# A change to a kernel

A Trainium2 kernel in raw Bass. Each change is traced through the code before it is run; then its result is given, and at the end why.

## The inputs

From the reference program:

~~~python
D_MODEL = 1024
BATCH = 1
SEQ = 256
DEPTH = 2
DA_HEADS = 4
DA_HEAD_DIM = 64
DA_WIDTH = DA_HEADS * 2 * DA_HEAD_DIM
CONV_CH = 512
CONV_WIDTH = 31
SB_HEADS = 8
SB_HEAD_DIM = 64
SB_WIDTH = SB_HEADS * SB_HEAD_DIM
N_BRANCH = 3
Q_BLOCK = 128
ROPE_THETA = 10000.0
MAX_POS_OFFSET = 1024
EPS = 1e-6
NEG_INF = -1e30
IN_SIZES = (DA_WIDTH, DA_WIDTH, DA_WIDTH, 2 * CONV_CH, SB_WIDTH, SB_WIDTH, SB_WIDTH, N_BRANCH * D_MODEL)
IN_COLS = sum(IN_SIZES)
IN_SPLITS = tuple(int(v) for v in np.cumsum(IN_SIZES)[:-1])
N_EXPERTS = 64
TOP_K = 8
N_GROUPS = 8
TOPK_GROUPS = 4
EXPERT_FF = 256
SHARED_FF = 256
ROUTED_SCALE = 2.5
EXPERT_BLOCK = 128
CTX_LEN = 256
GRID_W = 64
N_EVEN = (DEPTH + 1) // 2
N_ODD = DEPTH // 2
M_HEADS = 4
M_HEAD_DIM = D_MODEL // M_HEADS
M_WIDTH = M_HEADS * M_HEAD_DIM
M_CHUNK = 128
M_CONV = 3
P_WINDOWS = (2, 4, 8, 16)
P_GROUPS = len(P_WINDOWS)
P_GROUP_DIM = D_MODEL // P_GROUPS
P_WIDTH = P_GROUPS * P_GROUP_DIM
AB_WIDTH = M_WIDTH + P_WIDTH
def setup_inputs(seed=0):
    out = dict(first_inputs(seed))
    for name, value in second_inputs(seed + 1).items():
        if name != "x":
            out[name + "_2"] = value
    return out
def setup_inputs(seed=0):
    import zlib
    import numpy as np
    out = dict(_drawn_inputs(seed))
    spreads = {}
    factors = {'norm_mix_g': 4.078,
     'qn_g': 5.141,
     'kn_g': 6.735,
     'lam_q1': 4.167,
     'lam_k1': 6.063,
     'subln_g': 4.576,
     'b_dw': 5.315,
     'conv_ln_g': 6.273,
     'conv_ln_b': 8.0,
     'b_proj_b': 5.381,
     'g_pre_2': 3.778,
     'g_post_2': 7.163,
     'ab_mnorm_2': 22.421,
     'ab_pool_scale_2': 8.0,
     'c_sink_2': 64.0,
     'lam_q2': 2.858}
    for name, (base, spread) in spreads.items():
        noise = np.random.default_rng([zlib.crc32(name.encode()), seed]).standard_normal(out[name].shape)
        drawn = base * np.exp(spread * noise) if base else spread * noise
        out[name] = __import__('jax').numpy.asarray(drawn.astype(out[name].dtype))
    for name, factor in factors.items():
        out[name] = (out[name] * factor).astype(out[name].dtype)
    return out
~~~

## The kernel

This version passes the check below. Parts that the changes do not touch are left out, as marked.

~~~python
import math
from contextlib import ExitStack
import numpy as np
import concourse.bass as bass
# ... lines 5 to 10 stand in the diff
P = 128
D = 1024
# ... lines 13 to 16 left out
LAYERS = 2
EXPERTS = 64
# ... lines 19 to 24 stand in the diff
LAM_INIT = [0.8 - 0.6 * math.exp(-0.3 * l) for l in range(LAYERS)]
PAUSE = "pause"
CONST_COLS = {}
def make_consts():
    p = np.arange(P)
    cols = []
    at = [0]
    def add(name, a):
        a = np.asarray(a, np.float32).reshape(P, -1)
        CONST_COLS[name] = (at[0], a.shape[1])
        at[0] += a.shape[1]
        cols.append(a)
# ... lines 37 to 55 left out
    before = np.where(p[:, None] < p[None, :], 0.0, NEG)
    add("before", np.concatenate([before, np.zeros((P, P)), before], 1))
    add("tri_f", np.where(p[:, None] <= p[None, :], 0.0, NEG))
    add("tri_b", np.where(p[:, None] >= p[None, :], 0.0, NEG))
# ... lines 60 to 65 stand in the diff
    t = np.arange(256)
    band = []
# ... lines 68 to 83 left out
class Signal:
    def __init__(self, sem, name, table, ps):
        self.sem, self.name, self.table, self.ps, self.n = sem, name, table, ps, 0
    def __call__(self, *key, ps=None):
        self.n += 1
        if key:
            assert key not in self.table, key
            self.table[key] = (self.sem, self.n)
            self.ps[key] = ps
        return self.sem, 1
    def also(self, *key):
        assert key not in self.table, key
        self.table[key] = (self.sem, self.n)
    def all(self):
        return self.sem, self.n
class Kit:
    def __init__(self, nc, ctx, I, consts, out):
        self.nc, self.ctx, self.I, self.consts, self.out = nc, ctx, I, consts, out
        self.te, self.ac, self.ve, self.gp, self.sp = nc.tensor, nc.scalar, nc.vector, nc.gpsimd, nc.sync
        self.ev, self.ps = {}, {}
        self.pe = Signal(self.sem("matmul_done"), "pe", self.ev, self.ps)
        self.act = Signal(self.sem("act_done"), "act", self.ev, self.ps)
        self.dve = Signal(self.sem("dve_done"), "dve", self.ev, self.ps)
        self.pool = Signal(self.sem("pool_done"), "pool", self.ev, self.ps)
# ... lines 108 to 113 stand in the diff
    def sem(self, name):
        return self.ctx.enter_context(self.nc.semaphore(name))
    def sb(self, name, shape):
        return self.ctx.enter_context(self.nc.sbuf_tensor(name, shape, F32))
    def bank(self, *until, only=None):
        if only is None:
            only = self.rot[self.turn % len(self.rot)]
            self.turn += 1
        for key in self.until[only]:
            sem, value = yield key
            if self.te_seen.get(sem.name, 0) < value:
                self.te.wait_ge(sem, value)
                self.te_seen[sem.name] = value
        self.until[only] = until
        return self.banks[only]
# ... lines 129 to 134 left out
        if self.over or (self.need is not None and self.need not in K.ev):
# ... lines 136 to 142 left out
def run(K, programs, lasting=()):
    programs = [Program(g) for g in programs]
    moved = True
    while moved:
        moved = False
        for p in (*programs, *lasting):
            moved = p.go(K) or moved
    stuck = [p.need for p in programs if not p.over]
    assert not stuck, (stuck, [p.need for p in lasting])
def step(stream):
    got = None
    while True:
        try:
            key = stream.send(got)
# ... lines 157 to 162 left out
    for _ in range(n):
        yield PAUSE
def meet(K, eng, own, name, wait=True):
    K.ev[("end", name, own.name)] = own.all()
    if wait:
        for other in ("pe", "act", "dve", "pool"):
            sem, value = yield ("end", name, other)
            if value > 0 and not (other == "pe" and own.name == "pe"):
                eng.wait_ge(sem, value)
def products(te, o, pairs, first=True, last=True, lax=False):
    for i, (l, r) in enumerate(pairs):
        ins = te.matmul(o, l, r, start=(first and i == 0), stop=(last and i == len(pairs) - 1), skip_group_check=lax)
    return ins
class Arena:
    def __init__(self, K, at=0):
        self.K, self.at = K, at
    def __call__(self, *shape):
        n = int(np.prod(shape))
        a = self.K.ar[:, self.at:self.at + n]
        self.at += n
        assert self.at <= AR_COLS, self.at
        if len(shape) == 2:
            a = a.rearrange("p (a b) -> p a b", a=shape[0])
        if len(shape) == 3:
            a = a.rearrange("p (a b c) -> p a b c", a=shape[0], b=shape[1])
        return a
def memory(K):
    nc, ctx = K.nc, K.ctx
    K.cst = K.sb("cst", [P, K.consts.shape[1]])
    K.ring_t = K.sb("ring", [P, UNITS * UNIT])
    K.xT = K.sb("xT", [P, 8, 512])
    K.hT = K.sb("hT", [P, 4096])
    K.par = K.sb("par", [P, 928])
    K.ar = K.sb("ar", [P, AR_COLS])
    K.banks = [ctx.enter_context(nc.psum_tensor(f"ps{i}", [P, 512], F32)) for i in range(8)]
    K.wdw = [K.sb(f"wdw{l}", [P, 124]) for l in range(LAYERS)]
    K.pmisc = K.sb("pmisc", [P, P])
    K.cosT, K.sinT = K.sb("cosT", [P, 256]), K.sb("sinT", [P, 256])
    K.landed = [K.sem(f"ring_landed{i}") for i in range(UNITS + 1)]
    K.s_more = [[K.sem(f"more_landed{l}{i}") for i in range(2)] for l in range(LAYERS)]
    K.more = [[Signal(K.sem(f"more_{n}{l}"), n, K.ev, K.ps) for n in ("pe", "act", "dve")] for l in range(LAYERS)]
    K.h = K.hT[:, 0:2048].rearrange("p (k t) -> p k t", k=8)
    K.merged = K.hT[:, 2048:4096].rearrange("p (k t) -> p k t", k=8)
    K.ident, K.ones = C(K, "ident"), C(K, "ones")
    at = [0]
# ... lines 208 to 212 left out
    K.craw = col(24).rearrange("p (c k) -> p c k", c=3)
    K.cact = col(24).rearrange("p (c k) -> p c k", c=3)
    K.bmod = [col(48).rearrange("p (j k) -> p j k", j=6) for _ in range(LAYERS)]
    K.bmod2 = [col(24).rearrange("p (j k) -> p j k", j=3) for _ in range(2)]
    K.gmix, K.gffn, K.bprb, K.gpre, K.gpost = [[col(8) for _ in range(2)] for _ in range(5)]
    K.brow = [col(64) for _ in range(LAYERS)]
    K.bgate, K.sink = col(4), col(16)
    K.mods = [col(48).rearrange("p (c j k) -> p c j k", c=1, j=6) for _ in range(LAYERS)]
    K.mods2 = [col(48).rearrange("p (c j k) -> p c j k", c=2, j=3) for _ in range(2)]
    K.neglam, K.sublnS = [[col(1) for _ in range(LAYERS)] for _ in range(2)]
    K.lams, K.lexp = col(4), col(4)
    K.amix, K.affn = [[col(8) for _ in range(LAYERS)] for _ in range(2)]
    K.sc2, K.gt2 = [[col(16).rearrange("p (s k) -> p s k", s=2) for _ in range(2)] for _ in range(2)]
    K.e_x, K.t_x = [[col(MORE) for _ in range(LAYERS)] for _ in range(2)]
    K.e_int = [col(MORE).bitcast(I32) for _ in range(LAYERS)]
    K.n_int = [col(1).bitcast(I32) for _ in range(LAYERS)]
def C(K, name):
    o, n = CONST_COLS[name]
    return K.cst[:, o:o + n]
def k_major(flat, n, k=8):
    return flat[:, 0:k * n].rearrange("p (k n) -> p k n", k=k)
def ring_plan(K):
    I = K.I
# ... lines 236 to 248 left out
    def down(l, e, w2):
# ... lines 250 to 293 left out
    K.loads = []
    for key, units, parts in K.items:
# ... lines 296 to 298 left out
        K.flat[key] = K.ring_t[:, pos * UNIT:(pos + units) * UNIT]
        K.loads.append((key, [x[2] for x in under], [(dst(K.flat[key]), src) for dst, src in parts]))
        pos += units
def sp_program(K):
    sp, landed = K.sp, K.landed
    counts = [0] * len(landed)
    for n, (key, under, parts) in enumerate(K.loads):
# ... lines 306 to 310 left out
        for dst, src in parts:
# ... lines 312 to 319 left out
    arena = Arena(K)
    K.rows, K.lamrow, K.posi = arena(3, P), arena(8, 64), arena(256)
    K.rt0 = arena(1024)
    K.posf, K.ang, K.rn, K.wrap = [arena(256) for _ in range(4)]
    K.xin = K.hT[:, 0:2048].rearrange("p (i d) -> p i d", i=2)
    K.cin = K.hT[:, 2048:4096].rearrange("p (i d) -> p i d", i=2)
    I = K.I
    K.misc, at = [], 0
    K.misc_rows = []
# ... lines 329 to 346 left out
    K.n_rows = at
    K.PM = {k: K.pmisc[:, o:o + n] for k, o, n in K.misc}
def act_params(K):
    ac, I = K.ac, K.I
    def by_feature(v):
        return v.rearrange("(p k) -> p k", k=8)
    def load(dst, src, slow=False):
        K.ac.dma_start(dst, src, allow_slow_non_contiguous=slow).then_inc(K.s_par, 16)
# ... lines 355 to 363 left out
        for dst, n in ((K.gmix, "norm_mix_g"), (K.gffn, "norm_ffn_g"), (K.bprb, "b_proj_b")):
# ... lines 365 to 370 left out
        for dst, n in ((K.gpre, "g_pre_2"), (K.gpost, "g_post_2")):
# ... lines 372 to 377 left out
    for dst, src in K.misc_rows:
        load(dst, src)
def pe_modulation(K, name, l, conds, parts, only=None):
    te, n = K.te, len(conds)
# ... lines 382 to 404 left out
    ac, rt = K.ac, K.rt[name, l]
# ... lines 406 to 416 left out
def dve_modulation(K, name, l, conds, parts, bias, dst, params=False):
    ve, n = K.ve, len(conds)
# ... lines 419 to 433 left out
    te = K.te
# ... lines 435 to 437 left out
    for _ in range(3):
# ... lines 439 to 459 left out
    ac = K.ac
# ... lines 461 to 463 left out
    for _ in range(3):
# ... lines 465 to 483 left out
    ve, own = K.ve, K.dve.all
    mod = dve_modulation(K, "mod", 0, [0], 6, K.bmod[0], K.mods[0], params=True)
    for _ in range(3):
# ... lines 487 to 532 left out
    ac = K.ac
    for k in range(0, 8, 2):
        for key in before(k):
# ... lines 536 to 540 left out
    ac.activation(r, r, ACT.Exp, scale=-0.5).then_inc(*K.act("rstd", tag))
# ... lines 542 to 552 left out
        ins = K.te.matmul(b[:, 0:n], K.ones, sq[:, k, :], start=(k == 0), stop=(k == 7))
    ins.then_inc(*K.pe("norm_sum", tag, ps=b))
def dve_norm(K, tag, c0, n, h, scale, r):
    ve = K.ve
# ... lines 557 to 564 left out
def layer_memory(K):
    arena = Arena(K)
    K.sq8, K.r1 = arena(8, 256), arena(256)
    arena = Arena(K)
    K.qR, K.kR = arena(4, 256), arena(4, 256)
    K.va, K.vc = arena(2, 512), arena(2, 512)
    K.hpad, K.acc = arena(4, 286), arena(4, 256)
    K.qc, K.kc = K.merged[:, 0:4, :], K.merged[:, 4:8, :]
    keep = arena.at
    K.q_raw, K.q_sq, K.q_t1, K.q_r = [[arena(2, 256) for _ in range(2)] for _ in range(4)]
    arena = Arena(K, keep)
    K.oa, K.oc = arena(4, 256), arena(4, 256)
    K.diff = [dict(s=arena(2, 256), a=arena(256), st=arena(8), at=arena(3, P), o=arena(256), r=arena(256))
              for _ in range(2)]
    K.stick_z, K.stick_e = [[arena(384) for _ in range(2)] for _ in range(2)]
    K.lnm, K.lnr = arena(256), arena(256)
    K.rt1 = arena(1024)
    K.ob = K.hpad[:, :, 0:256]
    K.rt = {("mod", 0): K.rt0, ("mod", 1): K.rt1, ("mod2", 0): K.rt1, ("mod2", 1): K.rt1}
    arena = Arena(K)
    K.f_y, K.sg = [arena(256) for _ in range(3)], arena(8, 256)
# ... lines 586 to 701 left out
def dve_projections(K, l):
# ... lines 703 to 719 left out
    for it in range(4):
        turned, pr = (K.qR, K.kR)[it // 2], it % 2
# ... lines 722 to 741 left out
def pool_projections(K, l):
    gp = K.gp
# ... lines 744 to 984 left out
def dve_branches(K, l):
    bias = (lambda name, q: K.bmod[q]) if l == 0 else (lambda name, q: K.bmod2[q])
    dst = (lambda name, q: K.mods[q]) if l == 0 else (lambda name, q: K.mods2[q])
    K.ve.wait_ge(*K.dve.all())
# ... lines 989 to 991 left out
def pe_merge(K, l):
# ... lines 993 to 995 left out
    for br, o in enumerate((K.oa, K.ob, K.oc)):
# ... lines 997 to 1005 left out
        for key in ready[br]:
            te.wait_ge(*(yield key))
# ... lines 1008 to 1059 left out
def pool_merge(K, l):
    K.ev["end", ("branches", l), "pool"] = K.pool.all()
    yield from ()
def moe_memory(K):
# ... lines 1064 to 1083 stand in the diff
        at[0] += n
        return room[:, at[0] - n:at[0]]
# ... lines 1086 to 1090 left out
def pe_moe_start(K, l):
# ... lines 1092 to 1122 left out
    products(te, b[0:64, 128:129], [(K.rep[:, i, :], K.ones[:, 0:1])
                                    for i in range(2)]).then_inc(*K.pe("ranks", l, ps=b))
# ... lines 1125 to 1137 stand in the diff
    ac = K.ac
    yield from act_norm(K, ("ffn", l), 256, 256, K.h, [K.mods[l][:, 0, 3, :]], K.sq8, K.r1,
# ... lines 1140 to 1146 left out
    for i in range(2):
        for q in range(2):
            ac.wait_ge(*(yield ("h_turned", l, i, q)))
            ac.activation(K.hx[:, i, q * 512:(q + 1) * 512], K.ps["h_turned", l, i, q][:, :],
                          ACT.Copy).then_inc(*K.act("hx", l, i, q))
def dve_moe_start(K, l):
    ve, own = K.ve, K.dve.all
    yield from dve_norm(K, ("ffn", l), 256, 256, K.h, [K.affn[l]], K.r1)
    sc, bi, mk, posm, rep = K.sc, K.bi, K.mk, K.posm, K.rep
    s8, gs, rank, cmp1, cmp2, top8, den = K.s8, K.gs8, K.rank, K.cmp1, K.cmp2, K.top8, K.den
    ve.wait_ge(*own())
    ve.wait_ge(*(yield ("scores", l)))
    ve.tensor_tensor(bi, sc, K.brow[l].unsqueeze(1).to_broadcast([P, 2, 64]), ALU.add).then_inc(*K.dve())
# ... lines 1160 to 1163 left out
    ve.tensor_tensor(gs.rearrange("p i g -> p (i g)"), s8[:, :, 0], s8[:, :, 1], ALU.add).then_inc(*K.dve())
    tri8 = C(K, "tri8").rearrange("p (a b) -> p a b", a=8)
    for i in range(2):
# ... lines 1167 to 1172 left out
        ve.tensor_tensor(cmp2[:, i], gb, ga, ALU.is_equal).then_inc(*K.dve())
# ... lines 1174 to 1178 left out
        ve.tensor_reduce(rank[:, i, :], cmp1[:, i], AX, ALU.add).then_inc(*K.dve())
        ve.wait_ge(*own())
        ve.tensor_scalar(gs[:, i, :], rank[:, i, :], 3.5, None, ALU.is_lt).then_inc(*K.dve())
        ve.wait_ge(*own())
        ve.tensor_tensor(mv, bv, ga, ALU.mult).then_inc(*K.dve())
        ve.tensor_scalar(rank[:, i, :], gs[:, i, :], 1.0, 1.0e30, ALU.subtract, ALU.mult).then_inc(*K.dve())
        ve.wait_ge(*own())
        ve.tensor_tensor(mv, mv, rank[:, i, :].unsqueeze(2).to_broadcast([P, 8, 8]), ALU.add).then_inc(*K.dve())
        ve.wait_ge(*own())
        ve.max(top8[:, i, :], mk[:, i, :]).then_inc(*K.dve())
        ve.wait_ge(*own())
        ve.match_replace(rep[:, i, :], top8[:, i, :], mk[:, i, :], -3.0e38).then_inc(*K.dve())
        ve.wait_ge(*own())
        ve.tensor_tensor(rep[:, i, :], mk[:, i, :], rep[:, i, :], ALU.not_equal).then_inc(*K.dve())
    ve.wait_ge(*own())
    ve.tensor_tensor(mk, rep, sc, ALU.mult).then_inc(*K.dve())
    ve.wait_ge(*own())
    ve.tensor_reduce(den, mk, AX, ALU.add).then_inc(*K.dve())
    ve.wait_ge(*own())
    ve.tensor_scalar(den, den, 1e-20, None, ALU.add).then_inc(*K.dve())
    ve.wait_ge(*own())
    ve.reciprocal(den, den).then_inc(*K.dve())
# ... lines 1201 to 1206 stand in the diff
                         ALU.mult).then_inc(*K.dve("shared_g", l, j))
    ve.tensor_tensor(K.below, K.ones, C(K, "from_s"), ALU.subtract).then_inc(*K.dve("chosen", l))
    ve.wait_ge(*(yield ("ranks", l)))
    ps = K.ps["ranks", l]
    ve.scalar_tensor_tensor(posm, ps[:, 0:128].rearrange("p (i e) -> p i e", i=2), 1.0, rep, ALU.add,
                            ALU.mult).then_inc(*K.dve())
    ve.wait_ge(*own())
# ... lines 1214 to 1229 stand in the diff
    b = yield from K.bank(("g", l, p))
    for q in range(2):
# ... lines 1232 to 1240 left out
    for kk in range(8):
        for u in range(2):
            ins = te.matmul(b[BOTH[u], :], K.x_b[:, kk, BOTH[u]], w[u][:, :, kk, :], start=(kk == 0), stop=(kk == 7))
    ins.then_inc(*K.pe("up", l, p, ps=b))
    for u in range(2):
# ... lines 1246 to 1258 stand in the diff
    w = []
    for u in range(2):
        if p < PAIRS:
            te.wait_ge(*(yield ("ring", "down", l, 2 * p + u)))
            w.append(k_major(K.flat["down", l, 2 * p + u], D, 2))
        else:
            w.append(k_major(K.wbuf[u][1], D, 2))
    for q in range(2):
# ... lines 1267 to 1269 left out
        for j in range(2):
            for u in range(2):
                ins = te.matmul(b[BOTH[u], :], K.t_b[:, j * P + u * SLOTS:j * P + (u + 1) * SLOTS],
                                w[u][:, j, q * 512:(q + 1) * 512], start=(j == 0), stop=(j == 1))
        ins.then_inc(*K.pe("down", l, p, q, ps=b))
    for u in range(2):
# ... lines 1276 to 1287 stand in the diff
    b = yield from K.bank(("listed_sums", l), only=4)
    te.wait_ge(*(yield ("list_nb", l)))
    by_e = K.nb[0:64, 0:1].to_broadcast([64, P])
    products(te, b[:, 0:64], [(by_e, K.below[0:64, 0:64])])
# ... lines 1292 to 1298 stand in the diff
            yield from pe_scatter(K, l, p - 1)
        yield from pe_turn(K, l, p)
# ... lines 1301 to 1307 stand in the diff
    K.until = [(("res", l, 7),) for _ in range(8)]
def act_experts(K, l):
    ac = K.ac
    def gathered(p):
        ac.wait_ge(*(yield ("x_ps", l, p, 0)))
        if p > 0:
            ac.wait_ge(*(yield ("up", l, p - 1)))
        ac.activation(K.x_b[:, 0:4, :], K.ps["x_ps", l, p, 0][:, :].rearrange("p (k s) -> p k s", k=4),
                      ACT.Copy).then_inc(*K.act("x", l, p, 0))
    yield from gathered(0)
    for p in range(PAIRS + 1):
# ... lines 1319 to 1321 left out
        ac.activation(K.u_b, K.ps["up", l, p][:, 0:256], ACT.Silu).then_inc(*K.act("silu", l, p))
        if p < PAIRS:
            yield from gathered(p + 1)
        ac.wait_ge(*(yield ("down", l, p, 0)))
        if p > 0:
# ... lines 1327 to 1369 stand in the diff
    e_x, t_x = K.e_x[l], K.t_x[l]
# ... lines 1371 to 1376 left out
    ve.tensor_tensor(K.upto[0:64, :], K.below[0:64, 0:64], K.ident[0:64, 0:64], ALU.add).then_inc(*K.dve("list_nb", l))
# ... lines 1378 to 1381 left out
    ve.tensor_tensor(nrow, se[:, 1, :], se[:, 0, :], ALU.subtract).then_inc(*K.dve())
    ve.tensor_copy(K.n_int[l], se[:, 1, 63:64]).then_inc(*K.dve())
    ve.tensor_scalar(none, iota[:, 0:MORE], se[:, 1, 63:64], 1.0e6, ALU.is_ge, ALU.mult).then_inc(*K.dve())
    yield PAUSE
    ve.tensor_tensor(over, se[:, 1, :].unsqueeze(1).to_broadcast([P, MORE, 64]),
                     iota[:, 0:MORE].unsqueeze(2).to_broadcast([P, MORE, 64]), ALU.is_le).then_inc(*K.dve())
    yield PAUSE
    ve.wait_ge(*own())
    ve.tensor_reduce(e_x, over, AX, ALU.add).then_inc(*K.dve())
    yield PAUSE
    ve.wait_ge(*own())
    ve.tensor_tensor(over, over, nrow.unsqueeze(1).to_broadcast([P, MORE, 64]), ALU.mult).then_inc(*K.dve())
    yield PAUSE
    ve.wait_ge(*own())
    ve.tensor_reduce(t_x, over, AX, ALU.add).then_inc(*K.dve())
    ve.wait_ge(*own())
    ve.tensor_tensor(t_x, iota[:, 0:MORE], t_x, ALU.subtract).then_inc(*K.dve())
    ve.wait_ge(*own())
    ve.tensor_scalar(t_x, t_x, 1.0, float(SLOTS), ALU.add, ALU.mult).then_inc(*K.dve())
    ve.wait_ge(*own())
    ve.tensor_tensor(t_x, t_x, none, ALU.add).then_inc(*K.dve())
    ve.tensor_scalar(e_x, e_x, float(EXPERTS - 1), None, ALU.min).then_inc(*K.dve())
    ve.wait_ge(*own())
    ve.tensor_copy(K.e_int[l], e_x).then_inc(*K.dve("listed", l))
    ve.wait_ge(*own())
    yield PAUSE
def dve_experts(K, l):
    ve = K.ve
    def gathered(p):
        ve.wait_ge(*(yield ("x_ps", l, p, 1)))
        if p > 0:
# ... lines 1413 to 1420 stand in the diff
        ve.wait_ge(*(yield ("silu", l, p)))
# ... lines 1422 to 1439 stand in the diff
    a, b = K.wbuf[x % 2]
    for dst, n, k in ((a[:, 0, :], "w1", 8), (a[:, 1, :], "w3", 8), (b, "w2", 2)):
        src = K.I[n][l][bass.ds(e, 1), :, :].rearrange("a (p k) f -> p (a k f)", k=k)
        sp.dma_start(dst, src).then_inc(K.s_more[l][x % 2], 16)
# ... lines 1444 to 1448 left out
def more_blocks(K, l):
    for sig in (K.pe, K.act, K.dve):
        K.sp.wait_ge(*sig.all())
    total = K.nc.values_load(K.n_int[l][0:1, 0:1], min_val=0, max_val=MORE)
# ... lines 1453 to 1459 stand in the diff
                    if eng is not K.te or sig is not pe:
                        eng.wait_ge(*sig.all())
# ... lines 1462 to 1465 left out
    chain(1)
# ... lines 1467 to 1487 stand in the diff
        te.wait_ge(*landed[q])
    for kk in range(8):
        for u in range(2):
            w13 = K.wbuf[u][0].rearrange("p m (k f) -> p m k f", k=8)
            ins = te.matmul(g1[BOTH[u], :], K.x_b[:, kk, BOTH[u]], w13[:, :, kk, :], start=(kk == 0), stop=(kk == 7))
# ... lines 1493 to 1501 stand in the diff
        for j in range(2):
            for u in range(2):
                w2 = k_major(K.wbuf[u][1], D, 2)
                ins = te.matmul(bank[BOTH[u], :], K.t_b[:, j * P + u * SLOTS:j * P + (u + 1) * SLOTS],
                                w2[:, j, q * 512:(q + 1) * 512], start=(j == 0), stop=(j == 1))
# ... lines 1507 to 1515 stand in the diff
    g0, g1, o0, o1 = K.banks[4:8]
    ac.wait_ge(*(yield ("b_x_ps", l, x, 0)))
    ac.activation(K.x_b[:, 0:4, :], g0[:, :].rearrange("p (k s) -> p k s", k=4), ACT.Copy).then_inc(*act("b_x", l, x, 0))
    ac.wait_ge(*(yield ("b_up", l, x)))
    ac.activation(K.u_b, g1[:, 0:256], ACT.Silu).then_inc(*act("b_silu", l, x))
    ac.wait_ge(*(yield ("b_down", l, x, 0)))
    ac.activation(K.o_b[:, 0:512], o0[:, :], ACT.Copy).then_inc(*act("b_o", l, x, 0))
# ... lines 1523 to 1545 stand in the diff
    K.sq8b, K.r1b = arena(8, 512), arena(512)
    arena = Arena(K)
# ... lines 1548 to 1556 left out
    keep = arena.at
# ... lines 1558 to 1581 left out
def dve_scales2(K, l):
# ... lines 1583 to 1586 left out
    K.ve.wait_ge(*K.dve.all())
# ... lines 1588 to 1611 left out
def act_scan(K):
# ... lines 1613 to 1615 left out
    ac.activation(K.g16[0:16, :], K.ps["g16_ps",][0:16, :], ACT.Copy).then_inc(*K.act("g16"))
# ... lines 1617 to 1622 left out
    for d in range(2):
        if d == 1:
            ac.wait_ge(*(yield ("scan_turned", 0)))
        ac.wait_ge(*K.act.all())
# ... lines 1627 to 2006 left out
def pool_heads(K):
    gp = K.gp
# ... lines 2009 to 2011 left out
def pe_project_norm(K, tag, n, pairs, sq):
# ... lines 2013 to 2016 left out
    for k in range(8):
        b = yield from K.bank(("pn_y", tag, k))
        products(te, b[:, 0:n], pairs(k)).then_inc(*K.pe("pn_ps", tag, k, ps=b))
        if k > 0:
            te.wait_ge(*(yield ("pn_sq", tag, k - 1)))
            te.matmul(tot[:, 0:n], K.ones, sq[(k - 1) % 2], start=(k == 1), stop=False,
                      skip_group_check=True).then_inc(*K.pe("pn_add", tag, k - 1))
    te.wait_ge(*(yield ("pn_sq", tag, 7)))
    te.matmul(tot[:, 0:n], K.ones, sq[1], start=False, stop=True,
              skip_group_check=True).then_inc(*K.pe("pn_add", tag, 7, ps=tot))
# ... lines 2027 to 2073 left out
def pe_attention_start(K):
    te, h = K.te, K.h2
    hx = h[:, :, 256:512]
# ... lines 2077 to 2144 left out
def pe_gate_z(K):
    te, hx = K.te, K.h2[:, :, 256:512]
# ... lines 2147 to 2281 left out
def dve_attention(K):
# ... lines 2283 to 2285 left out
    for i in range(2):
        for k0 in (0, 4):
            ve.wait_ge(*(yield ("out_turned", i, k0)))
            dst = K.xo[:, i, :].rearrange("p (d k) -> p k d", k=8)[:, k0:k0 + 4, :]
# ... lines 2290 to 2317 left out
    yield from meet(K, K.ve, K.dve, ("experts", l))
def pool_layer(K, l):
# ... lines 2320 to 2325 stand in the diff
    yield from pe_heads(K)
    yield from pe_about(K)
# ... lines 2328 to 2347 left out
def build(nc, I, consts, out):
    with ExitStack() as ctx:
# ... lines 2350 to 2357 left out
        loads = Program(sp_program(K))
        run(K, [pe_start(K), act_start(K), dve_start(K)], [loads])
# ... lines 2360 to 2366 stand in the diff
w_proj_a w_dw b_dw conv_ln_g conv_ln_b w_proj_b b_proj_b w_proj_c w_out w_router b_router w1 w3 w2 ws1 ws3 ws2
c_2 ctx_2 c_ctx_2 w_mod_2 b_mod_2 g_pre_2 g_post_2 ab_w_in_2 ab_b_gate_2 ab_conv_2 ab_mnorm_2 ab_pool_w_2
# ... lines 2369 to 2385 left out
~~~

## The check

Each version is built for the chip and then run in the instruction-level simulator with its race detector on. The run must end, and the outputs must be finite and agree with the reference within bounds. A version can fail by a data race, a semaphore race, a deadlock, NaN or inf, wrong values, a read of memory that it has not written, or a refusal by the build. The simulator fills memory that was never written with NaN and refuses most reads of bytes that still belong to an earlier tile.

## Change 1, to the kernel above

~~~diff
--- before.py
+++ after.py
@@ -5,6 +5,7 @@
 from concourse import mybir
 F32 = mybir.dt.float32
 I32 = mybir.dt.int32
+U32 = mybir.dt.uint32
 ALU = mybir.AluOpType
 ACT = mybir.ActivationFunctionType
 AX = mybir.AxisListType.X
@@ -19,6 +20,7 @@
 PAIRS = EXPERTS // 2
 SLOTS = 64
 MORE = 32
+NO_TOKEN = 4096.0
 LN_EXP = "natural_log_exp_and_others"
 AR_COLS = 15976
 BOTH = (slice(0, SLOTS), slice(SLOTS, P))
@@ -60,6 +62,8 @@
     inv = (np.float32(10000.0) ** (-np.arange(0, 64, 2, dtype=np.float32) / np.float32(64))).astype(np.float32)
     add("inv", inv[p % 32][:, None])
     add("iota", np.broadcast_to(np.arange(64)[None, :], (P, 64)))
+    add("token", p[:, None] + np.array([[0.0, P]]) - NO_TOKEN)
+    add("token_row", np.broadcast_to((np.arange(256) - NO_TOKEN)[None, :], (P, 256)))
     add("eps", np.full((P, 1), EPS))
     a8 = np.arange(8)
     add("tri8", np.broadcast_to((a8[None, :] < a8[:, None]).astype(np.float32).reshape(1, 64), (P, 64)))
@@ -89,7 +93,8 @@
         if key:
             assert key not in self.table, key
             self.table[key] = (self.sem, self.n)
-            self.ps[key] = ps
+            if ps is not None:
+                self.ps[key] = ps
         return self.sem, 1
     def also(self, *key):
         assert key not in self.table, key
@@ -108,6 +113,7 @@
         self.s_c, self.s_x = self.sem("cond_landed"), self.sem("x_landed")
         self.s_par, self.s_out = self.sem("params_landed"), self.sem("out_written")
         self.n_par = 0
+        self.n_gather = [0, 0]
         self.until = [() for _ in range(8)]
         self.rot, self.turn, self.te_seen = list(range(8)), 0, {}
         self.items, self.flat = [], {}
@@ -1064,20 +1070,28 @@
     arena = Arena(K)
     K.mk, K.posm = arena(2, 64), arena(2, 64)
     K.count, K.below = arena(1), arena(P)
+    K.tok_w = arena(2, 64, 2)
+    K.slot, K.slot_row = arena(PAIRS + 1, 2), arena(PAIRS + 1).bitcast(U32)
     keep = arena.at
     K.sc, K.bi, K.rep = arena(2, 64), arena(2, 64), arena(2, 64)
     K.s8, K.gs8, K.rank = arena(16, 8), arena(2, 8), arena(2, 8)
     K.cmp1, K.cmp2 = arena(2, 8, 8), arena(2, 8, 8)
     K.top8, K.den = arena(2, 8), arena(2)
+    arena = Arena(K, keep + 1024)
+    K.f_s, K.wT = [arena(2, P) for _ in range(2)], [arena(256) for _ in range(2)]
+    K.u_b, K.g_b, K.o_b, K.t_b = arena(256), arena(256), arena(1024), arena(256)
+    K.more_one, K.more_at, K.more_tok_w = arena(2, 64), arena(2, 2), arena(2, 2, 2)
+    K.more_pick = arena(2, 2, 2 * 64)
+    K.wbuf = [[arena(2, 2048), arena(2048)], [arena(2, 2048), K.hT[:, 0:2048]]]
     arena = Arena(K, keep)
-    K.f_s, K.f_w = [arena(2, P) for _ in range(2)], [arena(2, P) for _ in range(2)]
-    K.x_b, K.u_b, K.g_b, K.o_b, K.t_b = arena(8, P), arena(256), arena(256), arena(1024), arena(512)
-    K.more_one, K.more_at = arena(2, 64), None
-    K.more_pick = arena(2, 2, 2 * 64)
-    K.more_at = arena(2, 4)
-    K.wbuf = [[arena(2, 2048), arena(2048)], [arena(2, 2048), K.hT[:, 0:2048]]]
+    K.x_b = arena(8, P)
     K.gs, K.ss = [K.ar[:, n:n + 512].rearrange("p (j t) -> p j t", j=2) for n in (AR_COLS - 1024, AR_COLS - 512)]
     K.hx = K.hT[:, 2048:4096].rearrange("p (i d) -> p i d", i=2)
+    K.x_g = [K.hT[:, 2048:3072], K.hT[:, 3072:4096]]
+    K.y_s = K.hT[:, 0:2048].rearrange("p (i d) -> p i d", i=2)
+    K.hx_rows = K.nc.dram_tensor("hx_rows", (256, D), F32).ap()
+    K.s_hx, K.s_gather = K.sem("hx_rows_kept"), [K.sem(f"gathered{i}") for i in range(2)]
+    K.s_beyond = [K.sem(f"beyond_gathered{l}") for l in range(LAYERS)]
     room = K.wbuf[0][0].rearrange("p a n -> p (a n)")
     at = [0]
     def take(n):
@@ -1125,13 +1139,12 @@
     w2 = k_major(K.flat["down", l, EXPERTS], D, 2)
     te.wait_ge(*(yield ("ring", "down", l, EXPERTS)))
     te.wait_ge(*(yield ("shared_g", l, 1)))
-    for k in range(8):
-        if k % 2 == 0:
-            yb = yield from K.bank(only=k // 2)
-        o = yb[:, (k % 2) * 256:(k % 2) * 256 + 256]
+    for n in range(4):
+        i, q = divmod(n, 2)
+        yb = yield from K.bank(only=n)
         for j in range(2):
-            ins = te.matmul(o, w2[:, j, k::8], K.gs[:, j, :], start=(j == 0 and k % 2 == 0), stop=False,
-                            skip_group_check=True)
+            ins = te.matmul(yb[:, :], K.gs[:, j, i * P:(i + 1) * P], w2[:, j, q * 512:(q + 1) * 512], start=(j == 0),
+                            stop=False, skip_group_check=True)
     ins.then_inc(*K.pe("shared_down", l))
     K.pe.also("used", "down", l, EXPERTS)
 def act_moe_start(K, l):
@@ -1201,6 +1214,9 @@
     ve.wait_ge(*own())
     for i in range(2):
         ve.tensor_scalar(mk[:, i, :], mk[:, i, :], den[:, i:i + 1], 2.5, ALU.mult, ALU.mult).then_inc(*K.dve())
+        ve.tensor_copy(K.tok_w[:, i, :, 0], C(K, "token")[:, i:i + 1].to_broadcast([P, 64])).then_inc(*K.dve())
+    ve.wait_ge(*own())
+    ve.tensor_copy(K.tok_w[:, :, :, 1], mk).then_inc(*K.dve())
     for j in range(2):
         ve.wait_ge(*(yield ("shared_silu", l, j)))
         ve.tensor_tensor(K.gs[:, j, :], K.ss[:, j, :], K.ps["shared_up", l, j][:, 256:512],
@@ -1214,16 +1230,24 @@
     ve.tensor_scalar(posm, posm, -1.0, None, ALU.add).then_inc(*K.dve("places", l))
     ve.tensor_copy(K.count[0:64, :], ps[0:64, 128:129]).then_inc(*K.dve("count", l))
     ve.wait_ge(*own())
-def pe_gather(K, l, p):
+def pe_slots(K, l, p, b, at):
     te, s = K.te, K.f_s[p % 2]
+    te.wait_ge(*(yield ("select", l, p)))
+    for u in range(2):
+        for i in range(2):
+            r = K.tok_w[:, i, 2 * p + u, :] if p < PAIRS else K.more_tok_w[:, u, i, :]
+            ins = te.matmul(b[BOTH[u], at:at + 2], s[:, i, BOTH[u]], r, start=(i == 0), stop=(i == 1))
+    K.ps["slot_ps", l, p] = b[:, at:at + 2]
+    return ins
+def pe_gathered(K, l, p):
+    te = K.te
     for q in range(2):
         b = yield from K.bank(("x", l, p, q))
         if q == 0:
-            te.wait_ge(*(yield ("select", l, p)))
+            te.wait_ge(*(yield ("gathered", l, p)))
         for k in range(4):
             c = (4 * q + k) * P
-            for i in range(2):
-                ins = te.matmul(b[:, k * P:(k + 1) * P], K.hx[:, i, c:c + P], s[:, i, :], start=(i == 0), stop=(i == 1))
+            ins = te.transpose(b[:, k * P:(k + 1) * P], K.x_g[p % 2][:, c:c + P], K.ident)
         ins.then_inc(*K.pe("x_ps", l, p, q, ps=b))
 def pe_up(K, l, p):
     te = K.te
@@ -1246,14 +1270,16 @@
         if p < PAIRS:
             K.pe.also("used", "up", l, 2 * p + u)
 def pe_turn(K, l, p):
-    te, w = K.te, K.f_w[p % 2]
-    b = yield from K.bank(("t", l, p))
+    te = K.te
+    b = yield from K.bank(*([("t", l, p), ("slot", l, p + 2)] if p + 2 <= PAIRS else [("t", l, p)]))
+    if p + 2 <= PAIRS:
+        yield from pe_slots(K, l, p + 2, b, 256)
     te.wait_ge(*(yield ("g", l, p)))
     for j in range(2):
-        te.transpose(b[:, j * P:(j + 1) * P], K.g_b[:, j::2], K.ident)
-    for i in range(2):
-        ins = te.transpose(b[:, 256 + i * P:256 + (i + 1) * P], w[:, i, :], K.ident)
+        ins = te.transpose(b[:, j * P:(j + 1) * P], K.g_b[:, j::2], K.ident)
     ins.then_inc(*K.pe("turned", l, p, ps=b))
+    if p + 2 <= PAIRS:
+        K.pe.also("slot_ps", l, p + 2)
 def pe_down(K, l, p):
     te = K.te
     w = []
@@ -1276,12 +1302,13 @@
         if p < PAIRS:
             K.pe.also("used", "down", l, 2 * p + u)
 def pe_scatter(K, l, p):
-    te, yb = K.te, K.banks[0:4]
+    te = K.te
+    te.wait_ge(*(yield ("w_turned", l, p)))
     for q in range(2):
         te.wait_ge(*(yield ("o", l, p, q)))
-    for k in range(8):
-        ins = te.matmul(yb[k // 2][:, (k % 2) * 256:(k % 2) * 256 + 256], K.o_b[:, k::8], K.t_b[:, 256:512], start=False,
-                        stop=False, skip_group_check=True)
+        for i in range(2):
+            ins = te.matmul(K.banks[2 * i + q][:, :], K.wT[p % 2][:, i * P:(i + 1) * P], K.o_b[:, q * 512:(q + 1) * 512],
+                            start=False, stop=False, skip_group_check=True)
     ins.then_inc(*K.pe("scattered", l, p))
 def pe_listing(K, l):
     te = K.te
@@ -1292,7 +1319,12 @@
     products(te, b[:, 64:128], [(by_e, K.upto[0:64, :])]).then_inc(*K.pe("list_sums", l, ps=b))
 def pe_experts(K, l):
     K.rot, K.turn = [4, 5, 6, 7], 0
-    yield from pe_gather(K, l, 0)
+    b = yield from K.bank(("slot", l, 0), ("slot", l, 1))
+    for p in range(2):
+        ins = yield from pe_slots(K, l, p, b, 2 * p)
+    ins.then_inc(*K.pe("slot_ps", l, 0))
+    K.pe.also("slot_ps", l, 1)
+    yield from pe_gathered(K, l, 0)
     for p in range(PAIRS + 1):
         yield from pe_up(K, l, p)
         if p > 0:
@@ -1301,7 +1333,7 @@
         if p == 4:
             yield from pe_listing(K, l)
         if p < PAIRS:
-            yield from pe_gather(K, l, p + 1)
+            yield from pe_gathered(K, l, p + 1)
         yield from pe_down(K, l, p)
     yield from pe_scatter(K, l, PAIRS)
     K.rot, K.turn = list(range(8)), 0
@@ -1327,43 +1359,49 @@
             ac.wait_ge(*(yield ("scattered", l, p - 1)))
         ac.activation(K.o_b[:, 0:512], K.ps["down", l, p, 0][:, :], ACT.Copy).then_inc(*K.act("o", l, p, 0))
 def dve_select(K, l, p):
-    ve, s, w = K.ve, K.f_s[p % 2], K.f_w[p % 2]
+    ve, s = K.ve, K.f_s[p % 2]
     iota = C(K, "iota")
     if p >= 2:
-        ve.wait_ge(*(yield ("x_ps", l, p - 2, 1)))
-        ve.wait_ge(*(yield ("turned", l, p - 2)))
+        ve.wait_ge(*(yield ("slot_ps", l, p - 2)))
     if p == PAIRS:
-        choose(K, K.dve, (K.posm, K.mk, K.e_x[l], K.t_x[l]), 0, s, w, K.more_one,
-               K.more_pick.rearrange("p b a (i e) -> p b a i e", i=2), K.more_at)
-        K.dve.also("select", l, p)
-        return
-    for u in range(2):
-        e = 2 * p + u
-        for i in range(2):
-            at = K.posm[:, i, e:e + 1]
-            ins = ve.tensor_scalar(s[:, i, BOTH[u]], iota, at, None, ALU.is_equal).then_inc(*K.dve())
-            ve.tensor_scalar(w[:, i, BOTH[u]], iota, at, K.mk[:, i, e:e + 1], ALU.is_equal,
-                             ALU.mult).then_inc(*K.dve())
+        choose(K, K.dve, (K.posm, K.mk, K.e_x[l], K.t_x[l]), 0, s)
+    else:
+        for u in range(2):
+            for i in range(2):
+                ve.tensor_scalar(s[:, i, BOTH[u]], iota, K.posm[:, i, 2 * p + u:2 * p + u + 1], None,
+                                 ALU.is_equal).then_inc(*K.dve())
     K.dve.also("select", l, p)
-def choose(K, dve, lists, x0, s, w, one, pick, at):
+def slot_rows(K, dve, p, ps):
+    K.ve.tensor_copy(K.slot[:, p, :], ps).then_inc(*dve())
+    return K.ve.tensor_scalar(K.slot_row[:, p:p + 1], ps[:, 0:1], NO_TOKEN, None, ALU.add).then_inc(*dve())
+def dve_slots(K, l, p):
+    K.ve.wait_ge(*(yield ("slot_ps", l, p)))
+    slot_rows(K, K.dve, p, K.ps["slot_ps", l, p])
+    K.dve.also("slot", l, p)
+def weights_turned(K, dve, p, w):
+    K.ve.wait_ge(*dve.all())
+    K.ve.tensor_scalar(w, C(K, "token_row"), K.slot[:, p, 0:1], K.slot[:, p, 1:2], ALU.is_equal, ALU.mult).then_inc(*dve())
+def choose(K, dve, lists, x0, s):
     ve, iota = K.ve, C(K, "iota")
+    one, at = K.more_one, K.more_at
+    pick = K.more_pick.rearrange("p b a (i e) -> p b a i e", i=2)
     posm, mk, e_x, t_x = lists
     for b in range(2):
         x, n = x0 + b, slice(b * SLOTS, (b + 1) * SLOTS)
         ve.tensor_scalar(one[:, b], iota, e_x[:, x:x + 1], None, ALU.is_equal).then_inc(*dve())
+        ve.tensor_copy(K.more_tok_w[:, b, :, 0], C(K, "token")).then_inc(*dve())
         for a, src in enumerate((posm, mk)):
             ve.wait_ge(*dve.all())
             ve.tensor_tensor(pick[:, b, a], src, one[:, b].unsqueeze(1).to_broadcast([P, 2, 64]),
                              ALU.mult).then_inc(*dve())
             ve.wait_ge(*dve.all())
-            ve.tensor_reduce(at[:, b, 2 * a:2 * a + 2], pick[:, b, a], AX, ALU.add).then_inc(*dve())
+            dst = at[:, b, :] if a == 0 else K.more_tok_w[:, b, :, 1]
+            ve.tensor_reduce(dst, pick[:, b, a], AX, ALU.add).then_inc(*dve())
         ve.wait_ge(*dve.all())
-        ve.tensor_scalar(at[:, b, 0:2], at[:, b, 0:2], t_x[:, x:x + 1], None, ALU.subtract).then_inc(*dve())
+        ve.tensor_scalar(at[:, b, :], at[:, b, :], t_x[:, x:x + 1], None, ALU.subtract).then_inc(*dve())
         ve.wait_ge(*dve.all())
         for i in range(2):
             ve.tensor_scalar(s[:, i, n], iota, at[:, b, i:i + 1], None, ALU.is_equal).then_inc(*dve())
-            ve.tensor_scalar(w[:, i, n], iota, at[:, b, i:i + 1], at[:, b, 2 + i:3 + i], ALU.is_equal,
-                             ALU.mult).then_inc(*dve())
 def dve_listing(K, l):
     ve, own, iota = K.ve, K.dve.all, C(K, "iota")
     nb, t1, se, none, nrow, over = K.nb, K.t1, K.se, K.none, K.nrow, K.over
@@ -1413,8 +1451,11 @@
             ve.wait_ge(*(yield ("up", l, p - 1)))
         ve.tensor_copy(K.x_b[:, 4:8, :], K.ps["x_ps", l, p, 1][:, :].rearrange("p (k s) -> p k s",
                                                                                k=4)).then_inc(*K.dve("x", l, p, 1))
-    ve.wait_ge(*(yield ("hx", l, 1, 1)))
-    yield from dve_select(K, l, 0)
+    for p in range(2):
+        yield from dve_select(K, l, p)
+    for p in range(2):
+        yield from dve_slots(K, l, p)
+    yield from dve_select(K, l, 2)
     yield from gathered(0)
     listing = dve_listing(K, l)
     for p in range(PAIRS + 1):
@@ -1422,18 +1463,43 @@
         if p > 0:
             ve.wait_ge(*(yield ("turned", l, p - 1)))
         ve.tensor_tensor(K.g_b, K.u_b, K.ps["up", l, p][:, 256:512], ALU.mult).then_inc(*K.dve("g", l, p))
-        if p < PAIRS:
-            yield from dve_select(K, l, p + 1)
+        if p >= 2:
+            ve.wait_ge(*(yield ("scattered", l, p - 2)))
+        weights_turned(K, K.dve, p, K.wT[p % 2])
+        K.dve.also("w_turned", l, p)
         ve.wait_ge(*(yield ("turned", l, p)))
         if p > 0:
-            ve.wait_ge(*(yield ("scattered", l, p - 1)))
-        ve.tensor_copy(K.t_b, K.ps["turned", l, p][:, :]).then_inc(*K.dve("t", l, p))
+            ve.wait_ge(*(yield ("down", l, p - 1, 1)))
+        ve.tensor_copy(K.t_b, K.ps["turned", l, p][:, 0:256]).then_inc(*K.dve("t", l, p))
+        if p + 2 <= PAIRS:
+            yield from dve_slots(K, l, p + 2)
         if 4 <= p < 10:
             yield from step(listing)
+        if p + 3 <= PAIRS:
+            yield from dve_select(K, l, p + 3)
         if p < PAIRS:
             yield from gathered(p + 1)
         ve.wait_ge(*(yield ("down", l, p, 1)))
+        if p > 0:
+            ve.wait_ge(*(yield ("scattered", l, p - 1)))
         ve.tensor_copy(K.o_b[:, 512:1024], K.ps["down", l, p, 1][:, :]).then_inc(*K.dve("o", l, p, 1))
+def pool_experts(K, l):
+    gp = K.gp
+    for i in range(2):
+        for q in range(2):
+            gp.wait_ge(*(yield ("hx", l, i, q)))
+    gp.dma_start(K.hx_rows.rearrange("(i p) d -> p i d", i=2), K.hx).then_inc(K.s_hx, 16)
+    gp.wait_ge(K.s_hx, 16 * (l + 1))
+    for p in range(PAIRS + 1):
+        gp.wait_ge(*(yield ("slot", l, p)))
+        if p >= 2:
+            gp.wait_ge(*(yield ("x_ps", l, p - 2, 1)))
+        fetch_rows(K, p, K.x_g[p % 2]).then_inc(K.s_gather[p % 2], 16)
+        K.n_gather[p % 2] += 16
+        K.ev["gathered", l, p] = (K.s_gather[p % 2], K.n_gather[p % 2])
+def fetch_rows(K, p, dst):
+    return K.gp.indirect_dma_start(dst, None, K.hx_rows, bass.IndirectOffsetOnAxis(ap=K.slot_row[:, p:p + 1], axis=0),
+                                   bounds_check=255, oob_is_err=False)
 def sp_load_more(K, l, x):
     sp, e_int = K.sp, K.e_int[l]
     e = sp.value_load(e_int[0:1, x:x + 1], min_val=0, max_val=EXPERTS - 1)
@@ -1453,7 +1519,7 @@
     def chain(q):
         with K.nc.If(total > 2 * q):
             landed = [sp_load_more(K, l, x) for x in (2 * q, 2 * q + 1)]
-            run(K, [pe_beyond(K, l, 2 * q, landed), act_beyond(K, l, 2 * q), dve_beyond(K, l, 2 * q)])
+            run(K, [pe_beyond(K, l, 2 * q, landed), act_beyond(K, l, 2 * q), dve_beyond(K, l, 2 * q), pool_beyond(K, l, 2 * q)])
             pe, act, dve = K.more[l]
             for eng, own in ((K.te, None), (K.ac, act), (K.ve, dve), (K.gp, None), (K.sp, None)):
                 for sig in (pe, act, dve):
@@ -1467,21 +1533,20 @@
     for eng in (K.te, K.ac, K.ve, K.gp, K.sp):
         for x in range(2):
             eng.wait_ge(*K.ev["more_w", l, x])
-def beyond_tiles(K):
-    pick = K.o_b[:, 0:512].rearrange("p (b a i e) -> p b a i e", b=2, a=2, i=2)
-    one = K.f_s[1].rearrange("p i n -> p (i n)")[:, 0:P].rearrange("p (b n) -> p b n", b=2)
-    at = K.f_w[1][:, 0, 0:8].rearrange("p (b n) -> p b n", b=2)
-    return K.f_s[0], K.f_w[0], one, pick, at
 def pe_beyond(K, l, x, landed):
-    te, pe = K.te, K.more[l][0]
-    s, w = beyond_tiles(K)[0:2]
+    te, pe, s = K.te, K.more[l][0], K.f_s[0]
     g0, g1, o0, o1 = K.banks[4:8]
     te.wait_ge(*(yield ("b_select", l, x)))
+    for u in range(2):
+        for i in range(2):
+            ins = te.matmul(g0[BOTH[u], 0:2], s[:, i, BOTH[u]], K.more_tok_w[:, u, i, :], start=(i == 0), stop=(i == 1))
+    ins.then_inc(*pe("b_slot_ps", l, x))
+    te.wait_ge(*(yield ("b_slot", l, x)))
+    te.wait_ge(*(yield ("b_gathered", l, x)))
     for q, b in enumerate((g0, o0)):
         for k in range(4):
             c = (4 * q + k) * P
-            for i in range(2):
-                ins = te.matmul(b[:, k * P:(k + 1) * P], K.hx[:, i, c:c + P], s[:, i, :], start=(i == 0), stop=(i == 1))
+            ins = te.transpose(b[:, k * P:(k + 1) * P], K.x_g[0][:, c:c + P], K.ident)
         ins.then_inc(*pe("b_x_ps", l, x, q))
     for q in range(2):
         te.wait_ge(*(yield ("b_x", l, x, q)))
@@ -1493,9 +1558,7 @@
     ins.then_inc(*pe("b_up", l, x))
     te.wait_ge(*(yield ("b_g", l, x)))
     for j in range(2):
-        te.transpose(g0[:, j * P:(j + 1) * P], K.g_b[:, j::2], K.ident)
-    for i in range(2):
-        ins = te.transpose(g0[:, 256 + i * P:256 + (i + 1) * P], w[:, i, :], K.ident)
+        ins = te.transpose(g0[:, j * P:(j + 1) * P], K.g_b[:, j::2], K.ident)
     ins.then_inc(*pe("b_turned", l, x))
     te.wait_ge(*(yield ("b_t", l, x)))
     for q, bank in enumerate((o0, o1)):
@@ -1507,9 +1570,9 @@
         ins.then_inc(*pe("b_down", l, x, q))
     for q in range(2):
         te.wait_ge(*(yield ("b_o", l, x, q)))
-    for k in range(8):
-        ins = te.matmul(K.banks[k // 2][:, (k % 2) * 256:(k % 2) * 256 + 256], K.o_b[:, k::8], K.t_b[:, 256:512],
-                        start=False, stop=False, skip_group_check=True)
+        for i in range(2):
+            ins = te.matmul(K.banks[2 * i + q][:, :], K.wT[0][:, i * P:(i + 1) * P], K.o_b[:, q * 512:(q + 1) * 512],
+                            start=False, stop=False, skip_group_check=True)
     ins.then_inc(*pe("b_scattered", l, x))
 def act_beyond(K, l, x):
     ac, act = K.ac, K.more[l][1]
@@ -1523,23 +1586,46 @@
 def dve_beyond(K, l, x):
     ve, dve = K.ve, K.more[l][2]
     g0, g1, o0, o1 = K.banks[4:8]
-    s, w, one, pick, at = beyond_tiles(K)
-    choose(K, dve, (K.posm, K.mk, K.e_x[l], K.t_x[l]), x, s, w, one, pick, at)
+    choose(K, dve, (K.posm, K.mk, K.e_x[l], K.t_x[l]), x, K.f_s[0])
     dve.also("b_select", l, x)
+    ve.wait_ge(*(yield ("b_slot_ps", l, x)))
+    slot_rows(K, dve, PAIRS, g0[:, 0:2])
+    dve.also("b_slot", l, x)
+    weights_turned(K, dve, PAIRS, K.wT[0])
     ve.wait_ge(*(yield ("b_x_ps", l, x, 1)))
     ve.tensor_copy(K.x_b[:, 4:8, :], o0[:, :].rearrange("p (k s) -> p k s", k=4)).then_inc(*dve("b_x", l, x, 1))
     ve.wait_ge(*(yield ("b_silu", l, x)))
     ve.tensor_tensor(K.g_b, K.u_b, g1[:, 256:512], ALU.mult).then_inc(*dve("b_g", l, x))
     ve.wait_ge(*(yield ("b_turned", l, x)))
-    ve.tensor_copy(K.t_b, g0[:, :]).then_inc(*dve("b_t", l, x))
+    ve.tensor_copy(K.t_b, g0[:, 0:256]).then_inc(*dve("b_t", l, x))
     ve.wait_ge(*(yield ("b_down", l, x, 1)))
     ve.tensor_copy(K.o_b[:, 512:1024], o1[:, :]).then_inc(*dve("b_o", l, x, 1))
-def dve_residual(K, l):
+def pool_beyond(K, l, x):
+    K.gp.wait_ge(*(yield ("b_slot", l, x)))
+    fetch_rows(K, PAIRS, K.x_g[0]).then_inc(K.s_beyond[l], 16)
+    K.ev["b_gathered", l, x] = (K.s_beyond[l], 8 * x)
+def act_sum(K, l):
+    for i in range(2):
+        K.ac.activation(K.y_s[:, i, 0:512], K.banks[2 * i][:, :], ACT.Copy).then_inc(*K.act("y", l, i, 0))
+    yield from ()
+def pe_sum(K, l):
     for k in range(8):
-        o = K.banks[k // 2][:, (k % 2) * 256:(k % 2) * 256 + 256]
-        x = K.xT[:, k, 256:512]
+        b = K.banks[4 + k // 2]
+        for i in range(2):
+            if k == 0:
+                for q in range(2):
+                    K.te.wait_ge(*(yield ("y", l, i, q)))
+            ins = K.te.transpose(b[:, (k % 2) * 256 + i * P:(k % 2) * 256 + (i + 1) * P], K.y_s[:, i, k::8], K.ident)
+        if k % 2 == 1:
+            ins.then_inc(*K.pe("y_turned", l, k - 1))
+            K.pe.also("y_turned", l, k)
+def dve_sum(K, l):
+    for i in range(2):
+        K.ve.tensor_copy(K.y_s[:, i, 512:1024], K.banks[2 * i + 1][:, :]).then_inc(*K.dve("y", l, i, 1))
+    for k in range(8):
+        K.ve.wait_ge(*(yield ("y_turned", l, k)))
+        o, x = K.banks[4 + k // 2][:, (k % 2) * 256:(k % 2) * 256 + 256], K.xT[:, k, 256:512]
         K.ve.scalar_tensor_tensor(x, o, K.mods[l][:, 0, 5, k:k + 1], x, ALU.mult, ALU.add).then_inc(*K.dve("res", l, k))
-    yield from ()
 def second_memory(K):
     K.h2 = K.hT[:, :].rearrange("p (k t) -> p k t", k=8)
     arena = Arena(K)
@@ -2320,6 +2406,7 @@
     yield from meet(K, K.gp, K.pool, ("before", l), wait=l == 0)
     yield from pool_projections(K, l)
     yield from pool_merge(K, l)
+    yield from pool_experts(K, l)
     yield from meet(K, K.gp, K.pool, ("experts", l))
 def pe_second(K):
     yield from pe_pools(K)
@@ -2360,7 +2447,7 @@
         for l in range(LAYERS):
             run(K, [pe_layer(K, l), act_layer(K, l), dve_layer(K, l), pool_layer(K, l)], [loads])
             more_blocks(K, l)
-            run(K, [dve_residual(K, l)])
+            run(K, [pe_sum(K, l), act_sum(K, l), dve_sum(K, l)])
         run(K, [pe_second(K), act_second(K), dve_second(K), pool_second(K)], [loads])
         assert loads.over, loads.need
 _INS = """x c positions w_mod b_mod norm_mix_g norm_ffn_g w_in qn_g kn_g lam_q1 lam_k1 lam_q2 lam_k2 subln_g
~~~

### Trace

1. Hunks in order.
- `U32`, `NO_TOKEN = 4096.0`, constants `token` (2 columns) and `token_row` (256 columns); `cst` grows by 1032 bytes per partition.
- `Signal`: `ps` is stored only when given. `Kit`: `n_gather`.
- `moe_memory`: new `tok_w`, `slot`, `slot_row`, `wT`, `more_tok_w`; `x_b` moves to `keep`; `x_g` and `y_s` alias `hT`; DRAM `hx_rows`; semaphores `s_hx`, `s_gather`, `s_beyond`.
- Shared down: banks 0 to 3 become token-major.
- `dve_moe_start` writes `tok_w`.
- `pe_slots`, `pe_gathered` replace `pe_gather`; `pe_turn`, `pe_scatter`, `pe_experts` follow.
- `dve_select`, `slot_rows`, `weights_turned`, `choose`, `dve_experts`: selection runs three pairs ahead; the "hx" wait leaves DVE.
- `pool_experts`, `fetch_rows`: store of `K.hx`, indirect gathers.
- Beyond programs, `pool_beyond`; `pe_sum`, `act_sum`, `dve_sum` replace `dve_residual`.

2. Arena size. `keep` = 128+128+1+128+256+66+33 = 740 columns. From 1764: `f_s` 512, `wT` 512, `u_b`/`g_b`/`o_b`/`t_b` 1792, more_* 128+4+8+512 = 652, reaching 5232. `wbuf` adds 4096+2048+4096 = 10240, ending at 15472, under `AR_COLS` 15976. `gs`/`ss` start at 14952 and overlap the tail of `wbuf[1][0]`; the old layout ended at 385+1024+3072+648+10240 = 15369 and overlapped them too, and the wait lines of `sp_load_more` are left out. The SBUF total cannot be formed, `UNITS * UNIT` being left out.

3. Does `x_b` (740 to 1764) clobber `sc`/`bi`/`rep` (740 to 1124) and the tiles after them? Those tiles take 384+160+256+18 = 818 columns, 740 to 1558. ACT writes `x_b` after "x_ps" 0, which follows "gathered" 0, "slot" 0, "slot_ps" 0 and "select" 1. That DVE count lies after the last use of `rep` in `dve_moe_start`, and PE's "ranks" read was waited on by DVE. Ordered. `sq8`/`r1` (columns 0 to 2304) lie under `tok_w`; it is written after "scores", which depends on the normed `h`.

4. Slot values. A filled slot gives token − 4096 and its weight; adding 4096 gives 0..255. An empty slot sums to 0 and gives 4096, above `bounds_check=255`, so with `oob_is_err=False` the row is skipped and `x_g` keeps older finite rows of `hx`. For it `token_row` (−4096..−3841) never equals 0, so its `wT` row is zero. `slot_row` as U32 output from an fp32 PSUM input is below 2^24. `x_g` was written by ACT as `K.hx` before any gather.

5. Gather against the store of `hx`. Pool waits all four "hx" keys, stores, then `gp.wait_ge(K.s_hx, 16 * (l + 1))` before the first gather overwrites `x_g`. Gather p waits "x_ps" p−2, q=1, the last reader of `x_g[p % 2]`. Counts: p=0 → sem0 16, p=1 → sem1 16, p=32 → sem0 272; layer 1 continues at 288. Each gather is issued after PE consumed the previous value of its semaphore, so no wait is ambiguous.

6. Bank rotation, `rot` = [4,5,6,7]. Slots take bank 4, gathered(0) banks 5, 6, then up(0) 7, turn(0) 4 (waits "slot" 0 and 1), gathered(1) 5, 6, down(0) 7, 4 (waits "t" 0 and "slot" 2). In `pe_turn` the slot matmuls with `start` write columns 256:258 on separate quadrants per u, complete their two-matmul groups, and the transposes then clear bits only; the Trainium skill, "PSUM — Partial Sum Buffer", states that `first_mm` leaves data in place. Only DVE reads that bank, after "turned".

7. Cycle check. Turn(p) needs "select" p+2, issued by DVE in trip p−1 after "turned" p−1; select 2 precedes the loop. Gathered(p+1) needs "slot" p+1, issued in trip p−1. "select" 32 is issued at p=29, after the listing steps at p=4..9. `weights_turned` p needs "scattered" p−2, which PE issues in trip p−1. No cycle closes.

8. `f_s` and `wT`. Select p waits "slot_ps" p−2, the reader of `f_s[p % 2]`. `wT[p % 2]` is rewritten after "scattered" p−2. `weights_turned` waits `dve.all()` before reading `K.slot`. `t_b` now waits "down" p−1, q=1, its last reader.

9. `tok_w` against PE. `pe_slots` waits "select" p, a DVE count later than both `tok_w` copies. The two copies write elements 0 and 1 of the last dimension with `ve.wait_ge(*own())` between them. `mk` is read after that same wait.

10. `choose` in the main loop. `more_tok_w[:, b, :, 0]` is copied, then `dve.all()` is waited before the reduce into `[:, b, :, 1]`. `select` 32 covers both for PE. These tiles do not alias `o_b`.

11. Beyond chain. `chain(1)` gives x=2, wait `8 * 2` = 16 on `s_beyond[l]`; x=4 gives 32; each block adds 16, so the values match. `g0[:, 0:2]` is read by DVE, and PE's transposes into `g0` wait "b_slot". `wT[0]` is written before `b_x` q=1 on the same DVE semaphore, which PE waits on; that `tensor_copy` has a higher count. In `dve_beyond`, `slot_rows` rewrites `slot[:, 32]` and `slot_row[:, 32]`; the earlier gather's read finished before PE's "gathered" wait, which the block barrier covers. Whether these inputs enter the block depends on expert loads above 64 tokens; the lines hold either way.

12. `y_s` is `hT[:, 0:2048]`, also `K.h` and `wbuf[1][1]`. ACT and DVE write it after `meet` and after the final loop where every engine waits "more_w". Reads by PE finished by the meet or the block barrier. ACT reads banks 0 and 2, DVE banks 1 and 3: no shared bank.

13. `pe_sum` writes banks 4 to 7 after the "y" keys: its first transpose (k=0, i=0) after the two of i=0, the others after all four. k=0,1 fill bank 4; the increment comes at k=1, and "y_turned" 0 and 1 share it. DVE reads bank 4 while PE writes bank 5. Later bank users wait ("res", l, 7) through `K.until`. Earlier readers of banks 4 to 7 are ACT and DVE instructions that precede the "y" instructions on their engines.

14. Layouts. `pe_gathered` transposes `x_g[:, c:c + P]` into feature by slot, the same as the old `hx.T @ s`. Scatter: `wT[slot, token].T @ o_b[slot, feature]` into bank 2i+q matches the shared down `divmod(n, 2)`. `start=(j == 0)` covers the whole bank, and j=1 and the scatters accumulate. `y_s[:, i, k::8]` transposed gives feature 8p+k, matching the old `o_b[:, k::8]`.

15. `dram_tensor("hx_rows")` and the new semaphores sit in `moe_memory`; its call site is left out, but `build` loops over layers without calling it in the printed lines, and `16 * (l + 1)` agrees with one call. About 45 semaphores plus the ring's are in use, against the 256 on the core, of which some are reserved.

16. Forecast. No traced step ends in a fault. The riskiest new access is the indirect gather into `x_g`, which aliases `K.hx`; `gp.wait_ge(K.s_hx, 16 * (l + 1))` and the "x_ps" p−2 wait close it. The residual risk is a race in left-out lines or builder handling of the indirect DMA. A pass is expected.

Verdict before the run: it passes the check (chance of passing: 66 in 100).

### Result

The version passed the check. It also gave the right result on a Trainium2 chip.

## Why change 1 passed

A near version failed with a data race:

~~~text
PsumBankConflict: PSUM bank conflict (core 0): DVE READ(ps4) and the earlier PE WRITE(ps4) both use PSUM bank 4, partitions 0-31, and nothing orders them: the earlier instruction is PE instruction #1130 and engine DVE is only synchronized with PE instructions through #1128.
Prior Instruction I-2883 :  PE Matmult out=[dt.float32@ps4_set+2:[[512, 64], [1, 2]]] in=[dt.float32@ar_set+517:[[15976, 128], [1, 2]], dt.float32@ar_set+2148:[[15976, 128], [1, 64]]] start_tensor_calc=False stop_tensor_calc=True tile_size=(128, 64) tile_position=(0, 0) 
[cut]
~~~

From that version to this one (the hunks that bear on the fault; 4 others are left out):

~~~diff
--- before.py
+++ after.py
@@ -1237,5 +1238,6 @@
             r = K.tok_w[:, i, 2 * p + u, :] if p < PAIRS else K.more_tok_w[:, u, i, :]
             ins = te.matmul(b[BOTH[u], at:at + 2], s[:, i, BOTH[u]], r, start=(i == 0), stop=(i == 1))
-    ins.then_inc(*K.pe("slot_ps", l, p, ps=b[:, at:at + 2]))
+    K.ps["slot_ps", l, p] = b[:, at:at + 2]
+    return ins
 def pe_gathered(K, l, p):
     te = K.te
@@ -1277,4 +1279,6 @@
         ins = te.transpose(b[:, j * P:(j + 1) * P], K.g_b[:, j::2], K.ident)
     ins.then_inc(*K.pe("turned", l, p, ps=b))
+    if p + 2 <= PAIRS:
+        K.pe.also("slot_ps", l, p + 2)
 def pe_down(K, l, p):
     te = K.te
@@ -1318,5 +1322,7 @@
     b = yield from K.bank(("slot", l, 0), ("slot", l, 1))
     for p in range(2):
-        yield from pe_slots(K, l, p, b, 2 * p)
+        ins = yield from pe_slots(K, l, p, b, 2 * p)
+    ins.then_inc(*K.pe("slot_ps", l, 0))
+    K.pe.also("slot_ps", l, 1)
     yield from pe_gathered(K, l, 0)
     for p in range(PAIRS + 1):
@@ -1611,5 +1617,7 @@
                     K.te.wait_ge(*(yield ("y", l, i, q)))
             ins = K.te.transpose(b[:, (k % 2) * 256 + i * P:(k % 2) * 256 + (i + 1) * P], K.y_s[:, i, k::8], K.ident)
-        ins.then_inc(*K.pe("y_turned", l, k))
+        if k % 2 == 1:
+            ins.then_inc(*K.pe("y_turned", l, k - 1))
+            K.pe.also("y_turned", l, k)
 def dve_sum(K, l):
     for i in range(2):
~~~

The tightest place is the first slot bank in `pe_experts`. Pairs 0 and 1 share bank 4, in columns 0:2 and 2:4, and DVE reads it in `slot_rows`. The rule comes from the Trainium skill, "PSUM — Partial Sum Buffer": two engines on one bank and quadrant at once collide, even at different columns. The message agrees with it.

The near version attached `ins.then_inc(*K.pe("slot_ps", l, p, ps=b[:, at:at + 2]))` inside `pe_slots`. "slot_ps" 0 therefore fired before pair 1's matmuls. The message names a PE write `ps4_set+2` with `[[512, 64], [1, 2]]`, `start_tensor_calc=False` and `tile_position=(0, 0)`. That is pair 1's u=0, i=1 matmul (`ar_set+517` is `tok_w` at i=1, expert 2, and `ar_set+2148` is `f_s[1]` at i=1), two instructions (#1130) past the #1128 that DVE had waited for. The DVE read is likely the copy of `b[:, 0:2]` for pair 0.

This version returns `ins` and increments once, after all eight matmuls: `ins.then_inc(*K.pe("slot_ps", l, 0))`, then `K.pe.also("slot_ps", l, 1)`. The same pattern stands in two more places, the turn bank and the four banks of `pe_sum`. `K.pe.also("slot_ps", l, p + 2)` follows "turned", and "y_turned" increments only when `k % 2 == 1`. What it prevents in `pe_sum` is not run.

The trace in hindsight. No single step decided it. Step 6 closed the turn bank ("Only DVE reads that bank, after 'turned'") and step 13 closed `pe_sum`. For the first slot bank, step 6 gave only its reuse wait. It never checked that "slot_ps" 0 waits for pair 1's matmuls, and step 16 ranked the gather as the riskiest access. Steps 2, 3 and 15 rested on left-out lines: the waits of `sp_load_more`, "scores" and the call of `moe_memory`. Step 15's "About 45 semaphores" was a guess: the code takes 23 besides the ring's. The pass settles SBUF space, the single `dram_tensor` call and the build of the indirect DMA. It does not show whether the beyond blocks ran.

To carry over. When several matmul results are packed into different columns of one PSUM bank and another engine reads them, check that what the reader waits on covers the last PE write into that bank and quadrant that does not itself wait for the read (for example an increment on that write, on a later matmul or transpose, or by another engine that has waited for one of these), and not just the write of its own columns.
